# A change to a kernel

A Trainium2 kernel in Tile. Each change is traced through the code before it is run; then its result is given, and at the end why.

## The inputs

From the reference program:

~~~python
D_MODEL = 1024
BATCH = 1
SEQ = 128
DEPTH = 1
DEC_BATCH = 1
DEC_SEQ = 1024
PAST_LEN = 128
GRID_W = 64
D_RNN = 1024
N_LRU_HEADS = 4
LRU_HEAD_DIM = D_RNN // N_LRU_HEADS
LRU_C = 8.0
CONV_W = 4
CONV_LEFT = 2
CONV_RIGHT = 1
D_FNET = 512
N_FNET_GROUPS = 8
FNET_GROUP_DIM = D_FNET // N_FNET_GROUPS
N_IN = 2 * D_RNN + D_FNET + 2 * D_MODEL
D_FF = ((8 * D_MODEL + 3 * 256 - 1) // (3 * 256)) * 256
EPS = 1e-6
kernel_name = "hybrid_rglru_fnet_diffusion_step"
_drawn_inputs = setup_inputs
def setup_inputs(seed: int = 0) -> dict:
    key = jax.random.key(seed)
    ks = jax.random.split(key, 26)
    f32 = jnp.float32
    nrm = lambda k, s, sc: jax.random.normal(k, s, f32) * sc
    u = jax.random.uniform(ks[15], (DEPTH, 2, D_RNN), f32, minval=0.9, maxval=0.999)
    a0 = u ** (1.0 / LRU_C)
    lru_lambda = jnp.log(a0) - jnp.log1p(-a0)
    return {
        "x_prompt": nrm(ks[0], (BATCH, SEQ, D_MODEL), 1.0),
        "x_sample": nrm(ks[1], (DEC_BATCH, DEC_SEQ, D_MODEL), 1.0),
        "state_lru": nrm(ks[2], (DEC_BATCH, DEPTH, 2, D_RNN), 0.5),
        "c": nrm(ks[3], (DEC_BATCH, D_MODEL), 1.0),
        "c_ctx": nrm(ks[4], (D_MODEL,), 1.0),
        "norm1_g": 1.0 + nrm(ks[5], (DEPTH, D_MODEL), 0.02),
        "norm2_g": 1.0 + nrm(ks[6], (DEPTH, D_MODEL), 0.02),
        "ada_w": nrm(ks[7], (DEPTH, D_MODEL, 6 * D_MODEL), 0.02),
        "ada_b": nrm(ks[8], (DEPTH, 6 * D_MODEL), 0.02),
        "w_in": nrm(ks[9], (DEPTH, D_MODEL, N_IN), D_MODEL ** -0.5),
        "b_in": nrm(ks[10], (DEPTH, N_IN), 0.02),
        "conv_w": nrm(ks[11], (DEPTH, CONV_W, D_RNN), CONV_W ** -0.5),
        "conv_b": nrm(ks[12], (DEPTH, D_RNN), 0.02),
        "lru_wa": nrm(ks[13], (DEPTH, 2, N_LRU_HEADS, LRU_HEAD_DIM, LRU_HEAD_DIM), LRU_HEAD_DIM ** -0.5),
        "lru_ba": nrm(ks[14], (DEPTH, 2, D_RNN), 0.02),
        "lru_wx": nrm(ks[16], (DEPTH, 2, N_LRU_HEADS, LRU_HEAD_DIM, LRU_HEAD_DIM), LRU_HEAD_DIM ** -0.5),
        "lru_bx": nrm(ks[17], (DEPTH, 2, D_RNN), 0.02),
        "lru_lambda": lru_lambda,
        "w_lru_out": nrm(ks[18], (DEPTH, D_RNN, D_MODEL), D_RNN ** -0.5),
        "w_fnet_out": nrm(ks[19], (DEPTH, D_FNET, D_MODEL), D_FNET ** -0.5),
        "w_out": nrm(ks[20], (DEPTH, D_MODEL, D_MODEL), D_MODEL ** -0.5),
        "ffn_w_in": nrm(ks[21], (DEPTH, D_MODEL, 2 * D_FF), D_MODEL ** -0.5),
        "ffn_w_out": nrm(ks[22], (DEPTH, D_FF, D_MODEL), D_FF ** -0.5),
        "final_g": 1.0 + nrm(ks[23], (D_MODEL,), 0.02),
    }
def setup_inputs(seed=0):
    import zlib
    import numpy as np
    out = dict(_drawn_inputs(seed))
    spreads = {}
    factors = {'norm1_g': 4.608, 'norm2_g': 7.801, 'lru_ba': 8.0, 'lru_bx': 7.469, 'final_g': 2.907}
    for name, (base, spread) in spreads.items():
        noise = np.random.default_rng([zlib.crc32(name.encode()), seed]).standard_normal(out[name].shape)
        drawn = base * np.exp(spread * noise) if base else spread * noise
        out[name] = __import__('jax').numpy.asarray(drawn.astype(out[name].dtype))
    for name, factor in factors.items():
        out[name] = (out[name] * factor).astype(out[name].dtype)
    return out
~~~

## The kernel

This version passes the check below. Parts that the changes do not touch are left out, as marked.

~~~python
import math
import sys
from contextlib import ExitStack
import numpy as np
import concourse.bass as bass
import concourse.tile as tile
from concourse import mybir
from concourse._compat import with_exitstack
F32 = mybir.dt.float32
F32R = mybir.dt.float32r
AF = mybir.ActivationFunctionType
ALU = mybir.AluOpType
PSUM = bass.MemoryType.PSUM
DRAM = bass.MemoryType.DRAM
P = 128
D = 1024
KD = D // P
LAT = 1024
CTX = 128
T = LAT + CTX
CH = T // 3
NF = 9 * 64 + CTX
FF = 2816
NJ = FF // P
GRPS = [[0, 1]] + [list(range(s, s + 4)) for s in range(2, NJ, 4)]
EPS = 1e-6
NT = 33
DBG = False
MARGIN = 2.0
_VECS = [("n1g", 8), ("n2g", 8), ("fg", 8), ("b_in", 36), ("cw", 32), ("cb", 8), ("ba", 16), ("bx", 16),
         ("lam", 16), ("st", 16), ("ada_b", 48), ("c", 16)]
VOFF, NV = {}, 0
for _n, _w in _VECS:
    VOFF[_n] = NV
    NV += _w
def v3(ap):
    return ap.rearrange("p (c n) -> p c n", c=3)
class Step:
    def __init__(self, t, pe, post=None, pieces=(), pre=None, before=None, quiet=False):
        self.t, self.pe, self.post, self.pieces, self.pre, self.before = t, pe, post, list(pieces), pre, before
        self.quiet = quiet
        self.cap = 3 - max(1, len(self.pieces))
@with_exitstack
def kernel_body(ctx: ExitStack, tc: tile.TileContext, xT, vecs, cbc, bfb, ada1, ada2, w_in, w_xf, gatew,
                         w_lru, w_fnet, w_out, w_uv, w_ff, w_ff2, dftc, dftx, identd, y_out, st_out):
    nc = tc.nc
    nc_v, nc_a, nc_p, nc_t, nc_s = nc.vector, nc.scalar, nc.gpsimd, nc.tensor, nc.sync
    cst = ctx.enter_context(tc.tile_pool(name="cst", bufs=1))
    wraw = ctx.enter_context(tc.tile_pool(name="wraw", bufs=3))
    whl = ctx.enter_context(tc.tile_pool(name="whl", bufs=3))
    lp = ctx.enter_context(tc.tile_pool(name="lp", bufs=4))
    tp = ctx.enter_context(tc.tile_pool(name="tp", bufs=NT))
    sm = ctx.enter_context(tc.tile_pool(name="sm", bufs=2))
    psz = ctx.enter_context(tc.tile_pool(name="psz", bufs=2, space=PSUM))
    psa = ctx.enter_context(tc.tile_pool(name="psa", bufs=2, space=PSUM))
    dr = ctx.enter_context(tc.tile_pool(name="dr", bufs=1, space=DRAM))
    ctx.enter_context(tc.manual_schedule())
    held = []
    def live():
        held[:] = [t for t in held if sys.getrefcount(t) > 3]
        return len(held)
    def TT(name, dt=F32, shape=(P, T)):
        t = tp.tile(list(shape), dt, name=name, tag="T")
        held.append(t)
        return t
    def LL(name, shape=(P, T)):
        return lp.tile(list(shape), F32, name=name, tag="L")
    def Z(name="z"):
        return psz.tile([P, 3, 512], F32, name=name, tag="z")
    def A(name="a"):
        return psa.tile([P, 512], F32, name=name, tag="a")
    gelu_d = dr.tile([KD, P, T], F32, name="gelu_d")
    p_d = dr.tile([KD, P, T], F32, name="p_d")
    sga_d = dr.tile([KD, P, T], F32, name="sga_d")
    sgb_d = dr.tile([KD, P, T], F32, name="sgb_d")
    gbob_d = dr.tile([KD, P, T], F32, name="gbob_d")
    vec = cst.tile([P, NV], F32, name="vec")
    nc_s.dma_start(vec[:], vecs)
    ident = cst.tile([P, P], F32, name="ident")
    nc_s.dma_start(ident[:], identd)
    adaw = {}
    def ada_load(q):
        adaw[q] = []
        for k in range(0, KD, 2):
            t = TT(f"ada{q}_{k}", shape=(P, 2, 512))
            nc_s.dma_start(t[:], ada1[q, k // 2])
            adaw[q].append(t)
# ... lines 88 to 93 left out
    def V(name, i=0, n=1):
        return vec[:, VOFF[name] + i:VOFF[name] + i + n]
    ones = cst.tile([P, P], F32, name="ones")
    nc_v.memset(ones, 1.0)
    omean = cst.tile([P, 2], F32, name="omean")
    nc_v.memset(omean, 1.0 / D)
    epst = cst.tile([P, 1], F32, name="epst")
    nc_v.memset(epst, EPS)
    stt = cst.tile([P, 16], F32, name="stt")
    s1 = cst.tile([P, 2, 8], F32, name="s1")
    b1 = cst.tile([P, 2, 8], F32, name="b1")
    mod1 = cst.tile([P, 2, 2, 2], F32, name="mod1")
    mods = cst.tile([P, 4, 2, 8], F32, name="mods")
    s2 = cst.tile([P, 2, 8], F32, name="s2")
    spn = cst.tile([P, 16], F32, name="spn")
    spp = cst.tile([P, 16], F32, name="spp")
    csil = cst.tile([P, 16], F32, name="csil")
# ... lines 111 to 113 left out
    state = {"dma": 0, "prep": 0}
    raws, hls = {}, {}
    def piece_dma(i):
        src = pieces[i]
        r = wraw.tile([P, 1024], F32, name="wr", tag="wr")
        nc_s.dma_start(r[:], src)
        raws[i] = r
    cost = {"A": 0.0, "D": 0.0}
    def piece_prep(i):
        r = raws.pop(i)
        h = whl.tile([P, 2, 1024], F32R, name="hl", tag="hl")
        nc_a.copy(h[:, 0], r)
        (nc_p if i in on_pool else nc_v).tensor_sub(h[:, 1], r, h[:, 0].bitcast(F32))
        hls[i] = h
        cost["A"] += 1.1
        cost["D"] += 1.25
    def advance(dma_to, prep_to):
        prep_to = min(prep_to, len(pieces))
        dma_to = min(dma_to, len(pieces))
        while state["prep"] < prep_to:
            if state["dma"] <= state["prep"]:
                piece_dma(state["dma"])
                state["dma"] += 1
            piece_prep(state["prep"])
            state["prep"] += 1
        while state["dma"] < dma_to:
            piece_dma(state["dma"])
            state["dma"] += 1
    def mm3(ps, hl, wk, ks, xhi, xlo, first, last):
        for k in ks:
            whi = hl[:, 0, wk(k) * P:(wk(k) + 1) * P]
            wlo = hl[:, 1, wk(k) * P:(wk(k) + 1) * P]
            passes = ((whi, xhi[k]), (whi, xlo[k]), (wlo, xhi[k]))
            for i, (w, xx) in enumerate(passes):
                for c in range(3):
                    nc_t.matmul(ps[:, c, :CH], w, xx[:, c * CH:(c + 1) * CH],
                                start=(k == first and i == 0), stop=(k == last and i == 2))
    def split(src, hi, lo, eng=None):
        (eng or nc_v.tensor_copy)(hi, src)
        nc_v.tensor_sub(lo, src, hi.bitcast(F32))
    def stat_sum(acc, lo, hi):
        n = (hi - lo) // P
        st = A("st")
        for t in range(n):
            nc_t.matmul(st[:, 2 * t:2 * t + 2], acc[:, lo + t * P:lo + t * P + P], omean[:], start=True, stop=True)
        r = sm.tile([P, 18], F32, name="r", tag="r")
        nc_a.activation(r[:, :2 * n], st[:, :2 * n], AF.Sqrt, bias=epst[:])
        rr = sm.tile([P, 18], F32, name="rr", tag="rr")
        nc_v.reciprocal(rr[:, :2 * n], r[:, :2 * n])
        return rr
    def stat_bcast(rr, dst):
        for t, o in enumerate(dst):
            dg = sm.tile([P, P], F32, name="dg", tag="dg", bufs=4)
            if t % 3 == 2:
                nc_a.mul(dg, ident, rr[:, 2 * t:2 * t + 1])
            else:
                nc_v.tensor_scalar(dg, ident, rr[:, 2 * t:2 * t + 1], None, op0=ALU.mult)
            nc_t.matmul(o, ones[:], dg[:], start=True, stop=True)
    acc = LL("acc")
    nc_a.activation(acc, x[0], AF.Square)
    for k in range(1, KD):
        sq = LL("sq")
        nc_a.activation(sq, x[k], AF.Square)
        nc_v.tensor_add(acc, acc, sq)
    def softplus():
        sp = LL("sp", (P, 144))
        lam = V("lam", 0, 16)
        nl = sp[:, 0:16]
        nc_v.tensor_scalar(nl, lam, -1.0, None, op0=ALU.mult)
        na = sp[:, 16:32]
        nc_v.tensor_tensor(na, nl, lam, op=ALU.min)
        ey = sp[:, 32:48]
        nc_a.activation(ey, na, AF.Exp)
        e2 = sp[:, 48:64]
        nc_v.tensor_scalar(e2, ey, 2.0, None, op0=ALU.add)
        e2r = sp[:, 64:80]
        nc_v.reciprocal(e2r, e2)
        zz = sp[:, 80:96]
        nc_v.tensor_mul(zz, ey, e2r)
        z2 = sp[:, 96:112]
        nc_v.tensor_mul(z2, zz, zz)
        ser = sp[:, 112:128]
        nc_v.memset(ser, 1.0 / 19.0)
        for n in range(17, 0, -2):
            nc_v.tensor_mul(ser, ser, z2)
            nc_v.tensor_scalar(ser, ser, 1.0 / n, None, op0=ALU.add)
        nc_v.tensor_mul(ser, ser, zz)
        pm = sp[:, 128:144]
        nc_v.tensor_scalar(pm, nl, 0.0, None, op0=ALU.max)
        nc_v.scalar_tensor_tensor(spp, ser, 2.0, pm, op0=ALU.mult, op1=ALU.add)
        nc_v.tensor_scalar(spn, spp, -8.0, None, op0=ALU.mult)
        nc_v.tensor_scalar(spp, spp, 8.0, None, op0=ALU.mult)
    hhi, hlo = [None] * KD, [None] * KD
    def ada_quarter(q):
        ps = A("adaps")
        for k in range(KD):
            nc_t.matmul(ps[:2, :], csil[:, 2 * k:2 * k + 2], adaw[q][k // 2][:, k % 2, :],
                        start=(k == 0), stop=(k == KD - 1))
        del adaw[q]
        row = LL("row", (P, 512))
        nc_a.copy(row[:2, :], ps[:2, :])
        return row
    def ada_cols(q, row):
        tr = A("tr")
        for i in range(4):
            nc_t.matmul(tr[:, 2 * i:2 * i + 2], row[:2, i * P:(i + 1) * P], ident[:2, :2], start=True, stop=True)
        trv = tr[:, :8].rearrange("p (s k v) -> p s v k", s=2, k=2)
        ks = slice(2 * q, 2 * q + 2)
        for v in range(2):
            nc_v.tensor_add(b1[:, v, ks], trv[:, 0, v, :], V("ada_b", 2 * q, 2))
            nc_v.scalar_tensor_tensor(s1[:, v, ks], trv[:, 1, v, :], 1.0, V("ada_b", 8 + 2 * q, 2),
                                      op0=ALU.add, op1=ALU.add)
            nc_v.tensor_mul(s1[:, v, ks], s1[:, v, ks], V("n1g", 2 * q, 2))
    def make_h(k):
        nc_a.activation(x[k][:, :LAT], x[k][:, :LAT], AF.Identity, bias=b1[:, 0, k:k + 1], scale=s1[:, 0, k:k + 1])
        nc_a.activation(x[k][:, LAT:], x[k][:, LAT:], AF.Identity, bias=b1[:, 1, k:k + 1], scale=s1[:, 1, k:k + 1])
        hhi[k] = TT(f"hhi{k}", F32R)
        hlo[k] = TT(f"hlo{k}", F32R)
        split(x[k], hhi[k], hlo[k], nc_a.copy)
    bg = []
    def drain(n=0):
        while len(bg) > n:
            bg.pop(0)[0]()
    def zpost_sigmoid_spill(dst, bi):
        def post(ps, m):
            s = TT("sg")
            nc_a.activation(v3(s[:]), ps[:, :, :CH], AF.Sigmoid, bias=V("b_in", bi + m))
            nc_p.dma_start(dst[m], s[:])
            cost["A"] += 1.3
        return post
    def zstep(piece, post, m, hi=None, lo=None, free=False):
        box = {}
        def pe(hl):
            ps = Z()
            box["ps"] = ps
            mm3(ps, hl[0], lambda k: k, range(KD), hi or hhi, lo or hlo, 0, KD - 1)
            if free:
                (hi or hhi).clear()
                (lo or hlo).clear()
        return Step(11.75, pe, lambda: post(box["ps"], m), [piece])
    def yr_post(ps, m):
        s = TT("gel")
        nc_a.activation(v3(s[:]), ps[:, :, :CH], AF.Gelu_apprx_tanh, bias=V("b_in", 8 + m))
        nc_p.dma_start(gelu_d[m], s[:])
        cost["A"] += 1.3
    env = {}
    def ada_dot(w, out):
        for v in range(2):
            nc_v.scalar_tensor_tensor(env["j"], w, 1.0, env["c"][v], op0=ALU.mult, op1=ALU.mult,
                                      accum_out=out[:, v:v + 1])
    def ada_tail_load(part2):
        if part2:
            env["h"] = []
            for k in range(6, 8):
                for part in range(2):
                    t = TT(f"adah{k}{part}", shape=(P, 1024))
                    nc_s.dma_start(t[:], ada2[part, k])
                    env["h"].append(t)
            return
        env["c"] = [TT(f"cb{v}", shape=(P, 1024)) for v in range(2)]
        for v in range(2):
            nc_s.dma_start(env["c"][v][:], cbc[v:v + 1, :].to_broadcast([P, 1024]))
        env["j"] = TT("junk", shape=(P, 1024))
    def ada_tail(k):
        for part in range(2):
            ada_dot(env["h"].pop(0), mod1[:, part, :, k - 6])
        for v in range(2):
            nc_v.tensor_add(b1[:, v, k:k + 1], mod1[:, 0, v, k - 6:k - 5], V("ada_b", k))
            nc_v.scalar_tensor_tensor(s1[:, v, k:k + 1], mod1[:, 1, v, k - 6:k - 5], 1.0, V("ada_b", 8 + k),
                                      op0=ALU.add, op1=ALU.add)
            nc_v.tensor_mul(s1[:, v, k:k + 1], s1[:, v, k:k + 1], V("n1g", k))
    def ada_tasks():
        def load(n):
            t = LL("adar", (P, 1024))
            nc_s.dma_start(t[:], ada2[2 + n // 8, n % 8])
            env[n] = t
        def start():
            load(0)
            load(1)
        def dot(n):
            if n + 2 < 32:
                load(n + 2)
            ada_dot(env[n], mods[:, n // 8, :, n % 8])
            del env[n]
# ... lines 298 to 330 left out
    def gate_steps(b):
# ... lines 332 to 334 left out
        for g in range(4):
            def pe(hl, g=g):
                ps = Z()
                box["ps"] = ps
                if g == 0:
                    box["hl"] = hl[0]
                mm3(ps, box["hl"], lambda k, g=g: 2 * g + k - 2 * hd, (2 * hd, 2 * hd + 1), xchi, xclo,
                    2 * hd, 2 * hd + 1)
            def post(g=g):
                t = TT(f"g{b}_{g}")
                d = g // 2
                nc_a.activation(v3(t[:]), box["ps"][:, :, :CH], AF.Sigmoid,
                                bias=V("ba" if g % 2 == 0 else "bx", 8 * d + b))
                box["g", g] = t
                cost["A"] += 1.3
                if g == 3:
                    bg.extend(lru_tasks(b, box))
                    if b % 2 == 1:
                        for q in (b - 1, b):
                            del xchi[q], xclo[q]
# ... lines 355 to 359 left out
        a, sq = [None, None], [None, None]
        e = {}
        def f_load():
            e["gel"] = LL("gelr")
            nc_s.dma_start(e["gel"][:], gelu_d[b])
        def f_exp(d):
            a[d] = TT(f"a{b}{d}")
            nc_a.activation(a[d], r[d], AF.Exp, scale=spn[:, 8 * d + b:8 * d + b + 1])
        def f_tanh(d):
            nc_a.activation(r[d], r[d], AF.Tanh, scale=spp[:, 8 * d + b:8 * d + b + 1])
        def f_ix(d):
            nc_v.tensor_mul(gi[d], gi[d], xc[b])
        def f_sq(d):
            sq[d] = TT(f"sq{b}{d}")
            nc_a.activation(sq[d], a[d], AF.Square)
        def f_m2(d):
            nc_v.scalar_tensor_tensor(r[d], sq[d], 1.0, r[d], op0=ALU.add, op1=ALU.mult)
        def f_sqrt(d):
            nc_a.activation(r[d], r[d], AF.Sqrt)
# ... lines 379 to 386 left out
                def rv(t, lo, hi):
                    return t[:, lo:hi][:, ::-1]
# ... lines 389 to 393 left out
        def f_rec():
            nc_v.tensor_add(sq[0], sq[0], sq[1])
# ... lines 396 to 412 left out
    F = {}
# ... lines 414 to 421 left out
    def xf_step(hf):
        box = {}
        def pe(hl):
            zs = [Z(), Z()]
            box["zs"] = zs
            for t in range(9):
                ps = zs[t // 6][:, (t % 6) // 2, (t % 2) * 256:(t % 2) * 256 + 256]
                for k in range(KD):
                    hl_k = hl[k // 4]
                    rh = hl_k[:, 0, (k % 4) * 256:(k % 4) * 256 + 256]
                    rl = hl_k[:, 1, (k % 4) * 256:(k % 4) * 256 + 256]
                    def tok(h):
                        if t == 8:
                            return h[:, LAT:]
                        return h[:, t:LAT:8]
                    nc_t.matmul(ps, tok(hhi[k]), rh, start=(k == 0), stop=False)
                    nc_t.matmul(ps, tok(hhi[k]), rl, start=False, stop=False)
                    nc_t.matmul(ps, tok(hlo[k]), rh, start=False, stop=(k == KD - 1))
        def post():
            xs = [TT(f"X{hf}{q}", shape=(P, 4, 256)) for q in range(3)]
            fx["X", hf] = xs
            bias = fx["dx"][:, None, 256 + 256 * hf:512 + 256 * hf]
            for t in range(0, 9, 2):
                n = 2 if t < 8 else 1
                z = box["zs"][t // 6][:, (t % 6) // 2, :n * 256].rearrange("p (a b) -> p a b", a=n)
                nc_v.tensor_add(xs[t // 4][:, t % 4:t % 4 + n, :], z, bias.to_broadcast([P, n, 256]))
            cost["D"] += 3.5
            box.clear()
        return Step(23.5, pe, post, [w_xf[hf, 0], w_xf[hf, 1]], before=xf_before if hf == 0 else None)
    def dft_a(ct):
        def pe(hl):
            X = fx["X", ct // 2]
            c0 = (ct % 2) * P
            u = TT("u", shape=(P, 2, 72, 8))
            uv = u.rearrange("p c n i -> p c i n")
            for q in range(4):
                ps = A()
                for e in range(2):
                    i = 2 * q + e
                    nc_t.matmul(ps[:, e * 144:(e + 1) * 144], X[i // 4][:, i % 4, c0:c0 + P],
                                fx["dc"][:, 0:144], start=True, stop=True)
                pv = ps[:, :288].rearrange("p (e c n) -> p c e n", e=2, c=2)
                nc_a.copy(uv[:, 0, 2 * q:2 * q + 2, :], pv[:, 0])
                nc_v.tensor_copy(uv[:, 1, 2 * q:2 * q + 2, :], pv[:, 1])
            fx["U", ct] = u
            uc = TT("uc", shape=(P, 256))
            ps = A()
            nc_t.matmul(ps[:, :256], X[2][:, 0, c0:c0 + P], fx["dx"][:, 0:256], start=True, stop=True)
            nc_v.tensor_copy(uc, ps[:, :256])
            fx["Uc", ct] = uc
            if ct % 2 == 1:
                del fx["X", ct // 2]
            cost["A"] += 2.0
            cost["D"] += 2.4
        return Step(2.6, pe)
    def dft_b(ct):
        def pe(hl):
            u = fx.pop(("U", ct)).rearrange("p c n i -> p c (n i)")
            va = TT("va", shape=(P, 4, 256))
            vb = TT("vb", shape=(P, 256))
            dc = fx["dc"]
            for q in range(3):
                ps = A()
                n = 2 if q < 2 else 1
                m = P if q < 2 else 64
                for e in range(n):
                    j = 2 * q + e
                    o = ps[:m, e * 256:(e + 1) * 256]
                    nc_t.matmul(o, u[:, 0, P * j:P * j + m], dc[:, 144:400], start=True, stop=False)
                    nc_t.matmul(o, u[:, 1, P * j:P * j + m], dc[:, 400:656], start=False, stop=True)
                if q < 2:
                    (nc_a.copy if q else nc_v.tensor_copy)(va[:, 2 * q:2 * q + 2, :],
                                                           ps[:].rearrange("p (e n) -> p e n", e=2))
                else:
                    nc_v.tensor_copy(vb[:m, :], ps[:m, :256])
            fx["V", ct] = (va, vb)
            cost["A"] += 0.7
            cost["D"] += 1.1
        return Step(4.3, pe)
    def dft_c(ct):
        def pe(hl):
            va, vb = fx.pop(("V", ct))
            uc = fx.pop(("Uc", ct))
            f = TT(f"F{ct}", shape=(P, NF))
            F[ct] = f
            dc = fx["dc"]
            ps = A()
            for e in range(4):
                o = ps[:, e * P:(e + 1) * P]
                nc_t.matmul(o, va[:, e, 0:P], dc[:, 656:784], start=True, stop=False)
                nc_t.matmul(o, va[:, e, P:256], dc[:, 784:912], start=False, stop=True)
            nc_a.copy(f[:, 0:512], ps)
            ps = A()
            o = ps[:, :64]
            nc_t.matmul(o, vb[:64, 0:P], dc[:64, 656:720], start=True, stop=False)
            nc_t.matmul(o, vb[:64, P:256], dc[:64, 784:848], start=False, stop=True)
            o = ps[:, 64:192]
            nc_t.matmul(o, dc[:, 144:272], uc[:, 0:P], start=True, stop=False)
            nc_t.matmul(o, dc[:, 400:528], uc[:, P:256], start=False, stop=True)
            nc_v.tensor_copy(f[:, 512:NF], ps[:, :192])
            cost["A"] += 0.7
            cost["D"] += 0.4
# ... lines 524 to 533 left out
    def load_l(key, src):
        t = LL("ld")
        nc_s.dma_start(t[:], src)
        lbox[key] = t
    def ob_step(m):
        box = {}
        def pe(hl):
            ps = Z()
            box["ps"] = ps
            for k in range(4):
                w = [[hl[0][:, e, (4 * r + k) * P:(4 * r + k + 1) * P] for e in range(2)] for r in range(2)]
                for r, c, lo, n in ((0, 0, 0, 352), (0, 1, 352, 352), (1, 2, 64, 448)):
                    for i, (we, x_) in enumerate(((0, fhi), (0, flo), (1, fhi))):
                        nc_t.matmul(ps[:, c, :n], w[r][we], x_[k][:, lo:lo + n],
                                    start=(k == 0 and i == 0), stop=(k == 3 and i == 2))
        def post():
            g = TT("gbob")
            s = lbox.pop(("sgb", m))
            ps = box["ps"]
            nc_v.tensor_mul(g[:, 0:352], ps[:, 0, :352], s[:, 0:352])
            nc_v.tensor_mul(g[:, 352:576], ps[:, 1, :224], s[:, 352:576])
            nc_v.tensor_mul(g[:, LAT:], ps[:, 1, 224:352], s[:, LAT:])
            def rows(t):
                return t[:, 576:LAT].rearrange("p (r w) -> p r w", w=64)[:, ::-1, :]
            pv = ps[:, 2, :448].rearrange("p (r w) -> p r w", w=64)
            nc_v.tensor_mul(rows(g)[:, :, 63:0:-1], pv[:, :, 1:64], rows(s)[:, :, 63:0:-1])
            nc_v.tensor_mul(rows(g)[:, :, 0:1], pv[:, :, 0:1], rows(s)[:, :, 0:1])
            nc_p.dma_start(gbob_d[m], g[:])
            cost["D"] += 2.2
            if m == KD - 1:
                fhi.clear()
                flo.clear()
        return Step(5.9, pe, post, [w_fnet[m]], pre=lambda: load_l(("sgb", m), sgb_d[m]))
    phi, plo = [None] * KD, [None] * KD
    def p_tasks():
        def f(k):
            t = LL("pl")
            nc_s.dma_start(t[:], p_d[k])
            lbox["p", k] = t
# ... lines 573 to 580 left out
        def __init__(self):
            self.c = [None] * 3
        def __getitem__(self, key):
            c = key[1].start // CH
            return self.c[c]
    mhi, mlo = [Packed() for _ in range(KD)], [Packed() for _ in range(KD)]
    unit = {"a": [None, 3], "b": [None, 3]}
    def unit_new(c):
        u = unit["b" if c == 2 else "a"]
        if u[1] == 3:
            u[0], u[1] = TT("mx", F32R, (P, 3, CH)), 0
        u[1] += 1
        return u[0][:, u[1] - 1, :]
    def oa_post(ps, m):
# ... lines 595 to 598 left out
        for c in range(3):
            sc = s[:, c * CH:(c + 1) * CH]
            mhi[m].c[c] = unit_new(c)
            nc_a.copy(mhi[m].c[c], sc)
# ... lines 603 to 605 left out
        cost["A"] += 1.4
    x2 = [None] * KD
    acc2 = {}
    def resid(dst, ps, gq, m, src, lo, hi):
        e = min(hi, LAT)
        nc_v.scalar_tensor_tensor(dst[:, lo:e], ps[:, :e - lo], mods[:, gq, 0, m:m + 1], src[:, lo:e],
                                  op0=ALU.mult, op1=ALU.add)
        if e < hi:
            nc_v.scalar_tensor_tensor(dst[:, e:hi], ps[:, e - lo:hi - lo], mods[:, gq, 1, m:m + 1], src[:, e:hi],
                                      op0=ALU.mult, op1=ALU.add)
    def resid2(dst, ps, gq, m, src):
        nc_v.scalar_tensor_tensor(dst[:, :768].rearrange("p (c n) -> p c n", c=2), ps[:, 0:2, :CH],
                                  mods[:, gq, 0, m:m + 1], src[:, :768].rearrange("p (c n) -> p c n", c=2),
                                  op0=ALU.mult, op1=ALU.add)
    def accum_sq(m, lo, hi, add, new=None):
        if lo not in acc2:
            if "a" not in acc2:
                acc2["a"] = LL("acc2")
            acc2[lo] = True
            nc_a.activation(acc2["a"][:, lo:hi], x2[m][:, lo:hi], AF.Square)
        else:
            s = (new or LL)("sq2", shape=(P, hi - lo))
            nc_a.activation(s, x2[m][:, lo:hi], AF.Square)
            add(acc2["a"][:, lo:hi], acc2["a"][:, lo:hi], s)
    def mm_chunks(ps, hl, ks, xhi, xlo, cs, bank):
        for k in ks:
            whi = hl[:, 0, k * P:(k + 1) * P]
            wlo = hl[:, 1, k * P:(k + 1) * P]
            for i, (w, xx) in enumerate(((whi, xhi[k]), (whi, xlo[k]), (wlo, xhi[k]))):
                for c in cs:
                    nc_t.matmul(bank(ps, c), w, xx[:, c * CH:(c + 1) * CH],
                                start=(k == 0 and i == 0), stop=(k == KD - 1 and i == 2))
    def wo_step(m, second):
        box = {}
        def pe(hl):
            if not second:
                box["ps"] = Z()
                mm_chunks(box["ps"], hl[0], range(KD), mhi, mlo, (0, 1), lambda ps, c: ps[:, c, :CH])
                if m >= 5:
                    lbox["wo", m] = hl[0]
            else:
                box["ps"] = A()
                w = lbox.pop(("wo", m)) if m >= 5 else hl[0]
                mm_chunks(box["ps"], w, range(KD), mhi, mlo, (2,), lambda ps, c: ps[:, :CH])
            if m == (4 if second else KD - 1):
                for k in range(KD):
                    for c in ((2,) if second else (0, 1)):
                        mhi[k].c[c] = mlo[k].c[c] = None
                unit["b" if second else "a"][0] = None
        def post():
            src = lbox.pop(("x", m, second))
            if not second:
                x2[m] = TT(f"x2_{m}")
                resid2(x2[m], box["ps"], 0, m, src)
                accum_sq(m, 0, 768, nc_v.tensor_add)
                cost["D"] += 1.9
                cost["A"] += 0.9
            else:
                nc_v.scalar_tensor_tensor(x2[m][:, 768:LAT], box["ps"][:, :256], mods[:, 0, 0, m:m + 1],
                                          src[:, :256], op0=ALU.mult, op1=ALU.add)
                nc_v.scalar_tensor_tensor(x2[m][:, LAT:], box["ps"][:, 256:CH], mods[:, 0, 1, m:m + 1],
                                          src[:, 256:CH], op0=ALU.mult, op1=ALU.add)
                accum_sq(m, 768, T, nc_p.tensor_add)
                cost["D"] += 0.7
                cost["A"] += 0.6
        def pre():
            n = CH if second else 768
            t = LL("ld", (P, n))
            nc_s.dma_start(t[:], xT[m][:, 768:] if second else xT[m][:, :768])
            lbox["x", m, second] = t
        return Step(3.95 if second else 7.85, pe, post, [] if second and m >= 5 else [w_out[m]], pre=pre)
    h2hi, h2lo = [None] * KD, [None] * KD
    nb = {}
    def norm2_sum(lo, hi):
        nb["rr"] = stat_sum(acc2["a"], lo, hi)
    def norm2_bcast01():
        z = Z("bc")
        nb["bc"] = z
        stat_bcast(nb["rr"], [z[:, t // 3, (t % 3) * P:(t % 3 + 1) * P] for t in range(6)])
    def norm2_bcast2():
        a = A("bc")
        nb["bc"] = a
        stat_bcast(nb["rr"], [a[:, t * P:(t + 1) * P] for t in range(3)])
    def two(ap):
        return ap.rearrange("p (c n) -> p c n", c=2)
    def norm2_tasks01():
        ts = {}
        def f(k):
            h2hi[k] = TT(f"h2hi{k}", F32R)
            h2lo[k] = TT(f"h2lo{k}", F32R)
            ts[k] = LL("n2t", (P, 768))
            nc_v.scalar_tensor_tensor(two(ts[k][:]), two(x2[k][:, :768]), s2[:, 0, k:k + 1],
                                      nb["bc"][:, 0:2, :CH], op0=ALU.mult, op1=ALU.mult)
            nc_a.activation(h2hi[k][:, :768], ts[k], AF.Identity, bias=mods[:, 1, 0, k:k + 1])
        def g(k):
            if k == 0:
                f(0)
            if k + 1 < KD:
                f(k + 1)
            nc_v.scalar_tensor_tensor(h2lo[k][:, :768], ts.pop(k), mods[:, 1, 0, k:k + 1],
                                      h2hi[k][:, :768].bitcast(F32), op0=ALU.add, op1=ALU.subtract)
        return [((lambda k=k: g(k)), 0.9, 2.0) for k in range(KD)]
    def norm2_all2():
        ts = {}
        parts = ((0, 768, LAT), (1, LAT, T))
        def f(k):
            ts[k] = LL("n2t", (P, CH))
            for v, lo, hi in parts:
                o = slice(lo - 768, hi - 768)
                nc_v.scalar_tensor_tensor(ts[k][:, o], x2[k][:, lo:hi], s2[:, v, k:k + 1], nb["bc"][:, o],
                                          op0=ALU.mult, op1=ALU.mult)
                nc_a.activation(h2hi[k][:, lo:hi], ts[k][:, o], AF.Identity, bias=mods[:, 1, v, k:k + 1])
        f(0)
        for k in range(KD):
            if k + 1 < KD:
                f(k + 1)
            t = ts.pop(k)
            for v, lo, hi in parts:
                nc_v.scalar_tensor_tensor(h2lo[k][:, lo:hi], t[:, lo - 768:hi - 768], mods[:, 1, v, k:k + 1],
                                          h2hi[k][:, lo:hi].bitcast(F32), op0=ALU.add, op1=ALU.subtract)
    shi, slo = {}, {}
    fbox = {}
    def u_post(ps, j):
        s = LL("sil")
        nc_a.activation(v3(s[:]), ps[:, :, :CH], AF.Silu)
        fbox["u", j] = s
        cost["A"] += 1.3
    def v_post(ps, j):
        s = fbox["u", j]
        nc_v.tensor_mul(v3(s[:]), ps[:, :, :CH], v3(s[:]))
        cost["D"] += 1.4
    def s_split(j):
        shi[j] = TT("shi", F32R)
        slo[j] = TT("slo", F32R)
        split(fbox.pop(("u", j)), shi[j], slo[j])
        cost["D"] += 2.1
    def fo_step(gi, m, split_after):
        js = GRPS[gi]
        n = len(js)
        per = 8 // n
        box = {}
        def pe(hl):
            ps = Z()
            box["ps"] = ps
            if m % per == 0:
                fbox["w"] = hl[0]
            mm3(ps, fbox["w"], lambda j: (m % per) * n + j - js[0], js, shi, slo, js[0], js[-1])
        def post():
            resid2(x2[m], box["ps"], 3, m, x2[m])
            resid(x2[m], box["ps"][:, 2, :], 3, m, x2[m], 768, T)
            cost["D"] += 1.6
            if m == KD - 1:
                for j in js:
                    del shi[j], slo[j]
                if split_after is not None:
                    s_split(split_after)
        return Step(1.47 * n, pe, post, [w_ff[gi - 1, m // 2] if n == 4 else w_ff2[m // 4]] if m % per == 0 else [])
    SPANS = ((640, T), (0, CH), (CH, 640))
    def last_step(si, ms):
        lo, hi = SPANS[si]
        js = GRPS[-1]
        box = {}
        def pe(hl):
            if hl:
                fbox["w"] = [(t[:, 0], t[:, 1]) for t in hl]
                r = wraw.tile([P, 1024], F32, name="wr", tag="wr")
                nc_s.dma_start(r[:], w_ff[len(GRPS) - 2, 3])
                wh, wl = TT("wh", F32R, (P, 1024)), TT("wl", F32R, (P, 1024))
                split(r, wh, wl, nc_a.copy)
                fbox["w"].append((wh, wl))
            ps = Z()
            box["ps"] = ps
            for b, m in enumerate(ms):
                w = fbox["w"][m // 2]
                for j in js:
                    o = (m % 2) * 4 + j - js[0]
                    whi, wlo = w[0][:, o * P:(o + 1) * P], w[1][:, o * P:(o + 1) * P]
                    for i, (ww, xx) in enumerate(((whi, shi[j]), (whi, slo[j]), (wlo, shi[j]))):
                        nc_t.matmul(ps[:, b, :hi - lo], ww, xx[:, lo:hi], start=(j == js[0] and i == 0),
                                    stop=(j == js[-1] and i == 2))
        def post():
            for b, m in enumerate(ms):
                resid(x2[m], box["ps"][:, b, :], 3, m, x2[m], lo, hi)
                accum_sq(m, lo, hi, nc_p.tensor_add, TT)
        return Step(0.0, pe, post, [w_ff[len(GRPS) - 2, q] for q in range(3)] if si == 0 and ms[0] == 0 else [])
    def final_bcast(si):
        lo, hi = SPANS[si]
        a = A("bc")
        nb["bc"] = a
        stat_bcast(nb["rr"], [a[:, t * P:(t + 1) * P] for t in range((hi - lo) // P)])
    def final_out(si):
        lo, hi = SPANS[si]
        for k in range(KD):
            t = TT("yt", shape=(P, hi - lo))
            nc_v.scalar_tensor_tensor(t, x2[k][:, lo:hi], V("fg", k), nb["bc"][:, :hi - lo], op0=ALU.mult,
                                      op1=ALU.mult)
            nc_s.dma_start(y_out[k][:, lo:hi], t[:])
    steps = []
    for m in range(KD):
        steps.append(zstep(w_in[8 + m], yr_post, m))
    gbp = zpost_sigmoid_spill(sgb_d, 28)
    gap = zpost_sigmoid_spill(sga_d, 20)
    gs = [zstep(w_in[28 + m], gbp, m) for m in range(KD)] + [zstep(w_in[20 + m], gap, m, free=m == KD - 1) for m in range(KD)]
    def g():
        return gs.pop(0)
    steps += [g(), g()]
    for hd in range(4):
        steps.append(zstep(w_in[2 * hd], xr_post, 2 * hd))
        steps.append(zstep(w_in[2 * hd + 1], xr_post, 2 * hd + 1))
        steps.append(g())
        steps.extend(gate_steps(2 * hd))
        steps.append(g())
        steps.extend(gate_steps(2 * hd + 1))
    steps += [g(), g()]
    steps += [xf_step(0), dft_a(0), xf_step(1), dft_b(0), dft_a(1), g(), dft_c(0), dft_b(1), dft_a(2), g(),
              dft_c(1), dft_b(2), dft_a(3), dft_c(2), dft_b(3), g(), dft_c(3)]
    gs[0].before = f_split
    steps += gs
    ob = [ob_step(m) for m in range(KD)]
    ob[0].before = lambda: bg.extend(p_tasks())
    steps += ob
    oa = []
    for m in range(KD):
        s = zstep(w_lru[m], oa_post, m, phi, plo, m == KD - 1)
        s.pre = lambda m=m: (load_l(("sga", m), sga_d[m]), load_l(("gbob", m), gbob_d[m]))
        oa.append(s)
    oa[0].before = drain
    steps += oa
    wo1 = [wo_step(m, False) for m in range(KD)]
    wo1[6].cap, wo1[7].cap = 1, 0
    steps += wo1
    wo2 = [wo_step(m, True) for m in (7, 6, 5, 0, 1, 2, 3, 4)]
    wo2[0].cap, wo2[1].cap = 0, 1
    wo2[1].before = lambda: norm2_sum(0, 768)
    wo2[2].before = lambda: (norm2_bcast01(), bg.extend(norm2_tasks01()))
    for q, n in ((3, 6), (4, 4), (5, 2), (6, 1), (7, 0)):
        wo2[q].before = lambda n=n: drain(n)
    for q in wo2:
        q.quiet = True
    steps += wo2
    uvs = []
    for j in range(NJ):
        uvs.append([zstep(w_uv[j], u_post, j, h2hi, h2lo), zstep(w_uv[NJ + j], v_post, j, h2hi, h2lo)])
    uv0 = {}
    def uv0_pe(hl):
        drain()
        bank = lambda ps, c: ps[:, c, :CH]
        zu, zv = Z(), Z()
        mm_chunks(zu, hl[0], range(0, 4), h2hi, h2lo, (0, 1), bank)
        norm2_sum(768, T)
        mm_chunks(zu, hl[0], range(4, 8), h2hi, h2lo, (0, 1), bank)
        norm2_bcast2()
# ... lines 858 to 862 left out
    def uv0_post():
        zu, zv = uv0.pop("z")
        u_post(zu, 0)
        v_post(zv, 0)
        s_split(0)
# ... lines 868 to 870 left out
    def add_uv(j, defer):
        u, v = uvs[j]
        if not defer:
            p0 = v.post
            v.post = lambda: (p0(), s_split(j))
        steps.extend([u, v])
        done_uv.add(j)
    for gi, js in enumerate(GRPS):
        for j in js:
            if j not in done_uv:
                add_uv(j, False)
        nxt = GRPS[gi + 1][0] if gi + 1 < len(GRPS) else None
        if nxt is not None:
            add_uv(nxt, True)
        if nxt is not None:
            for m in range(KD):
                steps.append(fo_step(gi, m, nxt))
            continue
        for si in range(3):
            ss = [last_step(si, ms) for ms in ((0, 1, 2), (3, 4, 5), (6, 7))]
            if si == 0:
                ss[0].before = acc2.clear
            else:
                ss[1].before = lambda si=si: norm2_sum(*SPANS[si - 1])
                ss[2].before = lambda si=si: final_bcast(si - 1)
                p2 = ss[2].post
                ss[2].post = lambda si=si, p2=p2: (p2(), final_out(si - 1))
            steps += ss
    ends = []
    for s in steps:
        if s in wo2:
            on_pool.update(range(len(pieces), len(pieces) + len(s.pieces)))
        pieces.extend(s.pieces)
        ends.append(len(pieces))
    advance(2, 0)
    ada_load(1)
    ada_tail_load(0)
    ada_load(2)
    ada_tail_load(1)
    advance(3, 0)
    row = ada_quarter(0)
    ada_cols(0, row)
    advance(3, 2)
    rr = stat_sum(acc, 0, T)
    bcz = Z("bc")
    stat_bcast(rr, [bcz[:, t // 3, (t % 3) * P:(t % 3 + 1) * P] for t in range(9)])
    for k in range(KD):
        nc_v.tensor_mul(v3(x[k][:]), v3(x[k][:]), bcz[:, :, :CH])
    make_h(0)
    make_h(1)
    row = ada_quarter(1)
    ada_cols(1, row)
    hl01 = [hls[0], hls[1]]
    zz01 = [None, None]
    def two_blocks(ks):
        for k in ks:
            for q in range(2):
                if zz01[q] is None:
                    zz01[q] = Z()
                mm3(zz01[q], hl01[q], lambda k: k, [k], hhi, hlo, 0, KD - 1)
    for v in range(2):
        nc_a.activation(env["c"][v], env["c"][v], AF.Silu)
    make_h(2)
    make_h(3)
    row = ada_quarter(2)
    two_blocks([0, 1])
    ada_tail(6)
    ada_cols(2, row)
    two_blocks([2, 3])
    make_h(4)
    make_h(5)
    ada_tail(7)
    two_blocks([4, 5])
    make_h(6)
    make_h(7)
    for q in range(2):
        mm3(zz01[q], hl01[q], lambda k: k, [6, 7], hhi, hlo, 0, KD - 1)
    x.clear()
    del hls[0], hls[1], hl01, row
    yr_post(zz01[0], 0)
    yr_post(zz01[1], 1)
    bg.append((softplus, 0, 5.0))
    bg.extend(ada_tasks())
    tP = 0.0
    cost["A"] = cost["D"] = 0.0
    nprev = 0
    for i in range(2, len(steps)):
        s = steps[i]
        if s.before is not None:
            s.before()
        if i + 1 < len(steps) and steps[i + 1].pre is not None and not getattr(steps[i + 1], "pd", False):
            steps[i + 1].pd = True
            steps[i + 1].pre()
        prep_to = ends[i] + s.cap
        advance(prep_to + 2, prep_to)
        hl = [hls[q] for q in range(ends[i] - len(s.pieces), ends[i])]
        s.pe(hl)
        for q in list(hls):
            if q < ends[i]:
                del hls[q]
        del hl
        cost["A"] = max(cost["A"], tP)
        cost["D"] = max(cost["D"], tP)
        tP += s.t
        while bg and ((not s.quiet and max(cost["A"], cost["D"]) < tP - MARGIN) or live() > NT - 4):
            f, ca, cd = bg.pop(0)
            f()
            cost["A"] += ca
            cost["D"] += cd
        cost["A"] = max(cost["A"], tP)
        cost["D"] = max(cost["D"], tP)
        if s.post is not None:
            s.post()
        if DBG:
            print(i, s.t, round(tP), round(cost["A"]), round(cost["D"]), len(bg), live())
        steps[i] = None
    nc_p.dma_start(st_out, stt[:])
    norm2_sum(*SPANS[2])
    final_bcast(2)
    final_out(2)
def _dft(n):
    j = np.arange(n)
    th = 2.0 * np.pi * ((j[:, None] * j[None, :]) % n) / n
    return np.cos(th), -np.sin(th)
def _consts():
    c16, s16 = _dft(16)
    c64, s64 = _dft(64)
    c128, s128 = _dft(128)
    i8 = np.eye(8)
# ... lines 1000 to 1005 left out
    return dftc, dftx, np.eye(P, dtype=np.float32)
def _blocks(w):
    k, n = w.shape
    return w.reshape(k // P, P, n // P, P).transpose(2, 1, 0, 3).reshape(n // P, P, k)
def _cols(v):
    v = np.asarray(v).reshape(-1, P)
    return v.T
def kernel(**inputs):
# ... lines 1014 to 1025 left out
        c2.reshape(2, KD, P).transpose(2, 1, 0).reshape(P, 16)], axis=1)
# ... lines 1027 to 1045 left out
    }
    nc = _bacc.Bacc("TRN2", target_bir_lowering=False, num_devices=1)
    arrays, args = {}, []
    for name, a in arrs.items():
        a = np.ascontiguousarray(a)
        arrays[f"in_{name}_dram"] = a
        args.append(nc.dram_tensor(f"in_{name}_dram", a.shape, _mybir.dt.from_np(a.dtype), kind="ExternalInput").ap())
    for i, shape in enumerate([(KD, P, T), (P, 16)]):
        args.append(nc.dram_tensor(f"out_{i}_dram", shape, F32, kind="ExternalOutput").ap())
# ... lines 1055 to 1058 left out
    y = np.ascontiguousarray(yT.T)
    st = r.results[0]["out_1_dram"].reshape(P, 2, KD).transpose(1, 2, 0).reshape(1, 1, 2, D)
    return (y[LAT:].reshape(1, CTX, D), y[:LAT].reshape(1, LAT, D), np.ascontiguousarray(st))
~~~

## The check

Each version is built for the chip and then run in the instruction-level simulator with its race detector on. The run must end, and the outputs must be finite and agree with the reference within bounds. A version can fail by a data race, a semaphore race, a deadlock, NaN or inf, wrong values, a read of memory that it has not written, or a refusal by the build. The simulator fills memory that was never written with NaN and refuses most reads of bytes that still belong to an earlier tile. Tile gives a tile its slot at its first write; tiles of one tag take their slots in the order in which the code first writes them, while other ready work may be reordered; a deadlock over slots is found when the kernel is built.

## Change 1, to the kernel above

~~~diff
--- before.py
+++ after.py
@@ -25,7 +25,6 @@
 GRPS = [[0, 1]] + [list(range(s, s + 4)) for s in range(2, NJ, 4)]
 EPS = 1e-6
 NT = 33
-DBG = False
 MARGIN = 2.0
 _VECS = [("n1g", 8), ("n2g", 8), ("fg", 8), ("b_in", 36), ("cw", 32), ("cb", 8), ("ba", 16), ("bx", 16),
          ("lam", 16), ("st", 16), ("ada_b", 48), ("c", 16)]
@@ -151,16 +150,19 @@
     def split(src, hi, lo, eng=None):
         (eng or nc_v.tensor_copy)(hi, src)
         nc_v.tensor_sub(lo, src, hi.bitcast(F32))
-    def stat_sum(acc, lo, hi):
-        n = (hi - lo) // P
+    def stat_mean(acc, lo, hi):
         st = A("st")
-        for t in range(n):
+        for t in range((hi - lo) // P):
             nc_t.matmul(st[:, 2 * t:2 * t + 2], acc[:, lo + t * P:lo + t * P + P], omean[:], start=True, stop=True)
+        return st
+    def stat_rsqrt(st, n):
         r = sm.tile([P, 18], F32, name="r", tag="r")
         nc_a.activation(r[:, :2 * n], st[:, :2 * n], AF.Sqrt, bias=epst[:])
         rr = sm.tile([P, 18], F32, name="rr", tag="rr")
         nc_v.reciprocal(rr[:, :2 * n], r[:, :2 * n])
         return rr
+    def stat_sum(acc, lo, hi):
+        return stat_rsqrt(stat_mean(acc, lo, hi), (hi - lo) // P)
     def stat_bcast(rr, dst):
         for t, o in enumerate(dst):
             dg = sm.tile([P, P], F32, name="dg", tag="dg", bufs=4)
@@ -169,12 +171,6 @@
             else:
                 nc_v.tensor_scalar(dg, ident, rr[:, 2 * t:2 * t + 1], None, op0=ALU.mult)
             nc_t.matmul(o, ones[:], dg[:], start=True, stop=True)
-    acc = LL("acc")
-    nc_a.activation(acc, x[0], AF.Square)
-    for k in range(1, KD):
-        sq = LL("sq")
-        nc_a.activation(sq, x[k], AF.Square)
-        nc_v.tensor_add(acc, acc, sq)
     def softplus():
         sp = LL("sp", (P, 144))
         lam = V("lam", 0, 16)
@@ -204,11 +200,13 @@
         nc_v.tensor_scalar(spn, spp, -8.0, None, op0=ALU.mult)
         nc_v.tensor_scalar(spp, spp, 8.0, None, op0=ALU.mult)
     hhi, hlo = [None] * KD, [None] * KD
-    def ada_quarter(q):
-        ps = A("adaps")
-        for k in range(KD):
+    def ada_mm(q, ks, ps=None):
+        ps = A("adaps") if ps is None else ps
+        for k in ks:
             nc_t.matmul(ps[:2, :], csil[:, 2 * k:2 * k + 2], adaw[q][k // 2][:, k % 2, :],
                         start=(k == 0), stop=(k == KD - 1))
+        return ps
+    def ada_row(q, ps):
         del adaw[q]
         row = LL("row", (P, 512))
         nc_a.copy(row[:2, :], ps[:2, :])
@@ -665,7 +663,7 @@
                                           src[:, :256], op0=ALU.mult, op1=ALU.add)
                 nc_v.scalar_tensor_tensor(x2[m][:, LAT:], box["ps"][:, 256:CH], mods[:, 0, 1, m:m + 1],
                                           src[:, 256:CH], op0=ALU.mult, op1=ALU.add)
-                accum_sq(m, 768, T, nc_p.tensor_add)
+                accum_sq(m, 768, T, nc_v.tensor_add if m == 4 else nc_p.tensor_add)
                 cost["D"] += 0.7
                 cost["A"] += 0.6
         def pre():
@@ -693,7 +691,7 @@
         def f(k):
             h2hi[k] = TT(f"h2hi{k}", F32R)
             h2lo[k] = TT(f"h2lo{k}", F32R)
-            ts[k] = LL("n2t", (P, 768))
+            ts[k] = TT("n2t", shape=(P, 768))
             nc_v.scalar_tensor_tensor(two(ts[k][:]), two(x2[k][:, :768]), s2[:, 0, k:k + 1],
                                       nb["bc"][:, 0:2, :CH], op0=ALU.mult, op1=ALU.mult)
             nc_a.activation(h2hi[k][:, :768], ts[k], AF.Identity, bias=mods[:, 1, 0, k:k + 1])
@@ -709,7 +707,7 @@
         ts = {}
         parts = ((0, 768, LAT), (1, LAT, T))
         def f(k):
-            ts[k] = LL("n2t", (P, CH))
+            ts[k] = TT("n2t", shape=(P, CH))
             for v, lo, hi in parts:
                 o = slice(lo - 768, hi - 768)
                 nc_v.scalar_tensor_tensor(ts[k][:, o], x2[k][:, lo:hi], s2[:, v, k:k + 1], nb["bc"][:, o],
@@ -775,29 +773,33 @@
                 fbox["w"].append((wh, wl))
             ps = Z()
             box["ps"] = ps
-            for b, m in enumerate(ms):
+            order = [(j, b, m) for j in js for b, m in enumerate(ms)]
+            if si > 0:
+                order = [(j, b, m) for b, m in enumerate(ms) for j in js]
+            for j, b, m in order:
                 w = fbox["w"][m // 2]
-                for j in js:
-                    o = (m % 2) * 4 + j - js[0]
-                    whi, wlo = w[0][:, o * P:(o + 1) * P], w[1][:, o * P:(o + 1) * P]
-                    for i, (ww, xx) in enumerate(((whi, shi[j]), (whi, slo[j]), (wlo, shi[j]))):
-                        nc_t.matmul(ps[:, b, :hi - lo], ww, xx[:, lo:hi], start=(j == js[0] and i == 0),
-                                    stop=(j == js[-1] and i == 2))
+                o = (m % 2) * 4 + j - js[0]
+                whi, wlo = w[0][:, o * P:(o + 1) * P], w[1][:, o * P:(o + 1) * P]
+                for i, (ww, xx) in enumerate(((whi, shi[j]), (whi, slo[j]), (wlo, shi[j]))):
+                    nc_t.matmul(ps[:, b, :hi - lo], ww, xx[:, lo:hi], start=(j == js[0] and i == 0),
+                                stop=(j == js[-1] and i == 2))
         def post():
             for b, m in enumerate(ms):
                 resid(x2[m], box["ps"][:, b, :], 3, m, x2[m], lo, hi)
-                accum_sq(m, lo, hi, nc_p.tensor_add, TT)
+            for m in ms:
+                accum_sq(m, lo, hi, nc_v.tensor_add if si == 2 and m > 5 else nc_p.tensor_add, TT)
         return Step(0.0, pe, post, [w_ff[len(GRPS) - 2, q] for q in range(3)] if si == 0 and ms[0] == 0 else [])
     def final_bcast(si):
         lo, hi = SPANS[si]
         a = A("bc")
         nb["bc"] = a
         stat_bcast(nb["rr"], [a[:, t * P:(t + 1) * P] for t in range((hi - lo) // P)])
-    def final_out(si):
+    def final_out(si, ks=range(KD), bc=None):
         lo, hi = SPANS[si]
-        for k in range(KD):
+        bc = nb["bc"] if bc is None else bc
+        for k in ks:
             t = TT("yt", shape=(P, hi - lo))
-            nc_v.scalar_tensor_tensor(t, x2[k][:, lo:hi], V("fg", k), nb["bc"][:, :hi - lo], op0=ALU.mult,
+            nc_v.scalar_tensor_tensor(t, x2[k][:, lo:hi], V("fg", k), bc[:, :hi - lo], op0=ALU.mult,
                                       op1=ALU.mult)
             nc_s.dma_start(y_out[k][:, lo:hi], t[:])
     steps = []
@@ -837,8 +839,8 @@
     wo2 = [wo_step(m, True) for m in (7, 6, 5, 0, 1, 2, 3, 4)]
     wo2[0].cap, wo2[1].cap = 0, 1
     wo2[1].before = lambda: norm2_sum(0, 768)
-    wo2[2].before = lambda: (norm2_bcast01(), bg.extend(norm2_tasks01()))
-    for q, n in ((3, 6), (4, 4), (5, 2), (6, 1), (7, 0)):
+    wo2[2].before = lambda: (norm2_bcast01(), bg.extend(norm2_tasks01()), drain(6))
+    for q, n in ((3, 4), (4, 3), (5, 2), (6, 1), (7, 0)):
         wo2[q].before = lambda n=n: drain(n)
     for q in wo2:
         q.quiet = True
@@ -892,9 +894,9 @@
                 ss[0].before = acc2.clear
             else:
                 ss[1].before = lambda si=si: norm2_sum(*SPANS[si - 1])
-                ss[2].before = lambda si=si: final_bcast(si - 1)
-                p2 = ss[2].post
-                ss[2].post = lambda si=si, p2=p2: (p2(), final_out(si - 1))
+                p1 = ss[1].pe
+                ss[1].pe = lambda hl, si=si, p1=p1: (p1(hl), final_bcast(si - 1))
+                ss[2].before = lambda si=si: final_out(si - 1, range(KD) if si == 1 else range(3))
             steps += ss
     ends = []
     for s in steps:
@@ -908,19 +910,23 @@
     ada_load(2)
     ada_tail_load(1)
     advance(3, 0)
-    row = ada_quarter(0)
-    ada_cols(0, row)
+    acc = LL("acc")
+    nc_a.activation(acc, x[0], AF.Square)
+    for k in range(1, KD):
+        if k == 4:
+            row = ada_row(0, ada_mm(0, range(KD)))
+            ada_cols(0, row)
+        sq = LL("sq")
+        nc_a.activation(sq, x[k], AF.Square)
+        nc_v.tensor_add(acc, acc, sq)
+    st = stat_mean(acc, 0, T)
     advance(3, 2)
-    rr = stat_sum(acc, 0, T)
+    rr = stat_rsqrt(st, 9)
     bcz = Z("bc")
     stat_bcast(rr, [bcz[:, t // 3, (t % 3) * P:(t % 3 + 1) * P] for t in range(9)])
-    for k in range(KD):
-        nc_v.tensor_mul(v3(x[k][:]), v3(x[k][:]), bcz[:, :, :CH])
-    make_h(0)
-    make_h(1)
-    row = ada_quarter(1)
-    ada_cols(1, row)
-    hl01 = [hls[0], hls[1]]
+    def xn(*ks):
+        for k in ks:
+            nc_v.tensor_mul(v3(x[k][:]), v3(x[k][:]), bcz[:, :, :CH])
     zz01 = [None, None]
     def two_blocks(ks):
         for k in ks:
@@ -928,14 +934,24 @@
                 if zz01[q] is None:
                     zz01[q] = Z()
                 mm3(zz01[q], hl01[q], lambda k: k, [k], hhi, hlo, 0, KD - 1)
+    xn(0, 1, 2, 3)
+    make_h(0)
+    xn(4)
+    make_h(1)
+    xn(5)
+    row = ada_row(1, ada_mm(1, range(KD)))
+    ada_cols(1, row)
+    xn(6, 7)
+    hl01 = [hls[0], hls[1]]
+    make_h(2)
+    row = ada_row(2, ada_mm(2, range(KD)))
     for v in range(2):
         nc_a.activation(env["c"][v], env["c"][v], AF.Silu)
-    make_h(2)
     make_h(3)
-    row = ada_quarter(2)
-    two_blocks([0, 1])
+    two_blocks([0])
+    ada_cols(2, row)
+    two_blocks([1])
     ada_tail(6)
-    ada_cols(2, row)
     two_blocks([2, 3])
     make_h(4)
     make_h(5)
@@ -947,6 +963,7 @@
         mm3(zz01[q], hl01[q], lambda k: k, [6, 7], hhi, hlo, 0, KD - 1)
     x.clear()
     del hls[0], hls[1], hl01, row
+    advance(5, 3)
     yr_post(zz01[0], 0)
     yr_post(zz01[1], 1)
     bg.append((softplus, 0, 5.0))
@@ -956,13 +973,13 @@
     nprev = 0
     for i in range(2, len(steps)):
         s = steps[i]
-        if s.before is not None:
-            s.before()
         if i + 1 < len(steps) and steps[i + 1].pre is not None and not getattr(steps[i + 1], "pd", False):
             steps[i + 1].pd = True
             steps[i + 1].pre()
         prep_to = ends[i] + s.cap
         advance(prep_to + 2, prep_to)
+        if s.before is not None:
+            s.before()
         hl = [hls[q] for q in range(ends[i] - len(s.pieces), ends[i])]
         s.pe(hl)
         for q in list(hls):
@@ -981,12 +998,14 @@
         cost["D"] = max(cost["D"], tP)
         if s.post is not None:
             s.post()
-        if DBG:
-            print(i, s.t, round(tP), round(cost["A"]), round(cost["D"]), len(bg), live())
         steps[i] = None
     nc_p.dma_start(st_out, stt[:])
-    norm2_sum(*SPANS[2])
+    bc = nb["bc"]
+    st = stat_mean(acc2["a"], *SPANS[2])
+    final_out(1, range(3, 5), bc)
+    nb["rr"] = stat_rsqrt(st, 2)
     final_bcast(2)
+    final_out(1, range(5, KD), bc)
     final_out(2)
 def _dft(n):
     j = np.arange(n)
~~~

### Trace

1. Hunks in order.
- `DBG` and its print removed.
- `stat_sum` split into `stat_mean` (tag "a") and `stat_rsqrt` (tags r, rr).
- The `acc`/`sq` loop moves into the prologue (tag "L", 4 slots).
- `ada_quarter` split into `ada_mm` and `ada_row`.
- `wo_step` second pass: the add for m=4 goes to VectorE.
- Both `n2t` tiles move from "L" to "T".
- `last_step`: j-outer matmul order for si=0; post split; some adds on VectorE.
- `final_out` takes `ks`, `bc`.
- wo2 drain counts change; `drain(6)` added.
- Tail hooks: `final_bcast` after `ss[1].pe`, `final_out` before `ss[2]`.
- Prologue reordered; `advance(5, 3)` added.
- `s.before()` moves after `pre` and `advance`.
- Ending: `final_out(1)` split around the last statistic.

2. Prologue, tag "L". First writes: acc, sq1, sq2, sq3, row0, sq4 to sq7. acc stays until `stat_mean`. row0 needs one sq released; sq1 is released by its `tensor_add`, issued earlier. row0 is released by the `ada_cols(0)` matmuls, issued before sq4. Three slots rotate without a cycle.

3. Prologue, tag "a" (2 slots). adaps0 is freed by the `row` copy; tr0 by the VectorE ops of `ada_cols`. `st` takes adaps0's slot, is read by the Sqrt in `stat_rsqrt(st, 9)`: 18 columns, equal to the 9 matmul pairs for T=1152. `advance(3, 2)` between them touches only wr and hl. adaps1, tr1, adaps2, tr2 each follow a tile whose readers are already issued.

4. Prologue, tag "z" (2 slots). bcz is last read by `xn(6, 7)`. `two_blocks([0])` writes zz01[0] into the free slot and zz01[1] into bcz's slot. On VectorE `xn(6, 7)` follows `ada_cols(1)`, whose matmuls precede `two_blocks`, so no cycle. Every `xn(k)` precedes `make_h(k)`; b1/s1 columns 0-1 come from `ada_cols(0)`, 2-3 from `ada_cols(1)` before `make_h(2)`, 4-5 from `ada_cols(2)` before `make_h(4)`, 6 and 7 from `ada_tail`. The Silu on `env["c"]` still precedes `ada_tail(6)`. `hl01` is bound before `two_blocks` is called. The tr2 matmuls between `two_blocks([0])` and `([1])` write a psa bank, apart from the open groups.

5. Prologue, tag "T" (33). At `make_h(1)`: 8 x, adaw[1] and adaw[2] 8, c 2, h 4, four hi/lo: 26, as before; junk is first written at `ada_tail(6)`. adaw[1] and adaw[2] are consumed earlier than before relative to `make_h(3)`. At `ada_tail(6)`: x[4..7], eight hi/lo, c, h, junk: 19.

6. `advance(5, 3)` prepares piece 2 into the third hl slot and DMAs pieces 3, 4. The loop at i=2 has ends=3, cap=2, so it would prepare up to 5 anyway. Harmless.

7. Moving `s.before()`. Now `steps[i+1].pre()` comes first and takes "L" slots. At oa[0]: oa[0].pre (2 tiles) and oa[1].pre (2 tiles) fill all four slots before `drain` runs. If p tasks remain, `LL("pl")` needs a fifth slot, freed only by `oa_post(0)`, which needs matmuls on phi. Does that happen? `bg.extend(p_tasks())` runs at ob[0]; eight ob steps of 5.9 follow, each with 2.2 VectorE cost, so the loop `while bg and ...` has about 3.7 spare per step. The p task costs are in lines left out (f_p, p_tasks). In the old order oa[0].pre already held two slots. The printed lines do not show a leftover task; this stays the open risk. `f_split` and `xf_before` are left out; `xf_before` still runs before `pe`.

8. wo2 steps, order m=7,6,5,0,1,2,3,4. At wo2[1]: pre of wo2[2], then `norm2_sum(0, 768)`; acc2 columns 0-768 were completed by wo1[7].post. "L" holds acc2, ld1, ld2, and sq2 in post: 4. With n2t out of "L", the count stays at 4 through wo2[7]. Tag "a": wo2[0] ps is freed by its post, `st` by the Sqrt.

9. wo2, tag "T". At wo2[2]: x2 8; c=2 units 16/3, 6 tiles; c=0,1 units were last read by wo1[7]. `drain(6)` runs g(0), g(1): f(0), f(1), f(2), six h2 tiles plus n2t tiles. At wo2[7] `drain(0)`: 8+6+16 = 30, plus at most two n2t: 32. f(7) is called in g(6), at wo2[6]: ts[6], ts[7], 32. Within 33. s2 and mods come from ada tasks, run by oa[0] at the latest. Tag "z": bc follows wo1[6] ps, already read; wo2 uses only "a".

10. `norm2_all2` in `uv0_pe` (call left out). x2 8 + h2 16 + two n2t = 26, and the c=2 units are free after wo2[7]. Each n2t [P,384] is written in each part before the reads of that part.

11. `last_step`, si=0. `ps[:, b, :512]` is bank b of a 3×512 fp32 tile. The Trainium skill, "PSUM — Partial Sum Buffer", states that a first matmul clears written-bits only in the bank it writes, so groups interleaved over three banks do not disturb each other. Each bank starts at j=18, i=0 and stops at j=21, i=2. `ss[0].before = acc2.clear` still precedes the first `accum_sq`; `lo not in acc2` still sends m=0 to the direct Square.

12. Tail hooks, si=1. ss[1].before: statistic of span (640,1152), complete after si=0's ss[2].post. After `p1(hl)`, `final_bcast(0)` writes bc0 (4 blocks, 512 columns) in the second "a" slot. ss[2].before: `final_out(0, range(8))` reads x2[k][640:1152], final since si=0. All eight outputs are written.

13. si=2. ss[1].before: `st` takes the slot of the earlier st; bc1 takes bc0's slot, whose eight reads were issued in si=1. `final_out(1, range(3))` reads x2[0..2][0:384], finished in si=1. Tag rr has 2 slots, each read by `stat_bcast` at once.

14. Ending. `bc` keeps bc1. `st` takes the other slot, after si=2's ss[2].post completes acc2[384:640]; n=256/128=2 matches `stat_rsqrt(st, 2)`. `final_bcast(2)` needs a slot: st is released by the Sqrt, so bc2 takes it while bc1 remains for k=5..7. Span 1 gets k=0-2, 3-4, 5-7: complete. `final_out(2)` reads `nb["bc"]`, now bc2.

15. Tag "T" in the tail. The h2 tiles are last read by uv j=21. Live: x2 8, shi/slo 8, wh/wl 2, up to 8 yt and 3 sq2: 29 at most, and yt is freed by its own DMA. Adds moved to VectorE have SBUF fp32 operands from partition 0; the read-modify-write chain on acc2 across GpSimd and VectorE is ordered by Tile.

16. Weighing. No printed line yields a fault certain on every schedule. The possible one is a slot deadlock in "L" at oa[0] if p tasks remain at `drain`, which rests on costs left out. Among printed accesses the riskiest is bc1 living beside st and bc2 in two "a" slots, closed by `nb["rr"] = stat_rsqrt(st, 2)` releasing st before `final_bcast(2)`. The forecast is a pass.

Verdict before the run: it passes the check (chance of passing: 77 in 100).

### Result

The version passed the check.

## Why change 1 passed

A near version deadlocked:

~~~text
DeadlockException: Deadlock detected!
Tile n2t_6726 (needed by I-6727, InstTensorScalarPtr from kernel.py::697) is waiting for a slot of tag 'L' of pool 'lp' (bufs=4); all of that tag's slots are held by acc2_6196, ld_6645, ld_6693, n2t_6721.
Tile a_6828 (needed by I-6829, InstMatmult from kernel.py::636) is waiting for a slot of tag 'a' (without tag= or offset=, a tile's tag is its name) of pool 'psa' (bufs=2); all of that tag's slots are held by a_6736, a_6785.
If the tiles on a line above must be live at the same time, raise bufs= for their tag or give some of them another tag.
  line 1062, in kernel: with _tile.TileContext(nc) as tc:
~~~

From that version to this one (the hunks that bear on the fault; 13 others are left out):

~~~diff
--- before.py
+++ after.py
@@ -694,5 +692,5 @@
             h2hi[k] = TT(f"h2hi{k}", F32R)
             h2lo[k] = TT(f"h2lo{k}", F32R)
-            ts[k] = LL("n2t", (P, 768))
+            ts[k] = TT("n2t", shape=(P, 768))
             nc_v.scalar_tensor_tensor(two(ts[k][:]), two(x2[k][:, :768]), s2[:, 0, k:k + 1],
                                       nb["bc"][:, 0:2, :CH], op0=ALU.mult, op1=ALU.mult)
~~~

The weak place is tag "L" of pool `lp` (`bufs=4`) in the wo2 steps. The change moves `s.before()` behind `steps[i + 1].pre()`, so at wo2[2] three slots are taken before `drain(6)` runs: acc2, the `ld` of wo2[2] and the `ld` of wo2[3]. `g(0)` calls `f(0)` and `f(1)` before its `ts.pop(k)` read, so two n2t tiles must live together. With `LL("n2t", (P, 768))` that makes five tiles for four slots.

The near version's message names that state: n2t_6726 waits while acc2_6196, ld_6645, ld_6693 and n2t_6721 hold the tag. n2t_6721 is released by a VectorE instruction written behind the waiting one, and the `ld` tiles by posts written later still. The "a" line likely follows from those blocked posts. Tile found this while building, so no program existed.

The line that keeps it right is `ts[k] = TT("n2t", shape=(P, 768))`, which leaves "L" with acc2, two `ld` and sq2. The rule is the message's: tiles of one tag that live together may not exceed `bufs`.

The first kernel had the `LL` line too. There `s.before()` ran ahead of the next `pre`, so each `drain(n)` saw at most acc2, one `ld` and two n2t: four. The swap without the other hunks is not run.

On a chip. No chip run of this version is shown, and a pass in the simulator leaves that open.

The trace in hindsight. The forecast was right. Step 8 decided it: with n2t out of "L", the tag holds acc2, two `ld` and sq2, four of four. Step 9 confirmed room in "T", at most 8+6+16+2 = 32 of 33. The slot counts recount correctly, but at least two statements are false. Step 7's 3.7 spare per ob step leaves out the 1.25 that `piece_prep` adds to `cost["D"]` for each piece and the `MARGIN` of 2.0, so the printed lines leave about 0.45 before the loop stops starting tasks. Step 5 says adaw[1] is consumed earlier, but it is read between `make_h(1)` and `make_h(2)` in both versions; only adaw[2] moved ahead of `make_h(3)`. Step 16 named bc1 beside st and bc2 as the riskiest printed access and did not single out the n2t move that the near version shows to be necessary. Step 7 rested on left-out p task costs; the clean build settles that doubt, with no slot deadlock at oa[0]. Step 10 rested on the left-out call in `uv0_pe`, and step 9 on left-out ada tasks for s2 and mods.

To carry over. When a change reorders a prefetch hook and a drain of queued work, recount the tiles of each small-`bufs` tag that must live together at the drain, including helpers that allocate tile k+1 before releasing tile k.
